# A change to a kernel

A Trainium2 kernel in raw Bass. Each change is traced through the code before it is run; then its result is given, and at the end why.

## The inputs

From the reference program:

~~~python
D_MODEL = 1024
BATCH = 1
SEQ = 1024
DEPTH = 2
RET_HEADS = 4
RET_DK = 128
RET_DV = 256
RET_CHUNK = 128
RET_THETA = 10000.0
DIL_HEADS = 8
DIL_HD = 64
DIL_PAIRS = ((128, 1), (512, 4), (2048, 16))
DIL_BLOCK = 128
ROPE_THETA = 500000.0
ROPE_DIMS = DIL_HD // 4
GDN_HEADS = 8
GDN_DK = 128
GDN_DV = 128
GDN_CHUNK = 64
GDN_CONV = 4
D_FF = 2816
FFN_CONV = 3
DN_ALPHA = (2.0 * DEPTH) ** 0.25
DN_BETA = (8.0 * DEPTH) ** -0.25
EPS = 1e-5
N_EVEN = (DEPTH + 1) // 2
N_ODD = DEPTH // 2
RET_QK_W = RET_HEADS * RET_DK
RET_V_W = RET_HEADS * RET_DV
DIL_W = DIL_HEADS * DIL_HD
EV_IN = 2 * RET_QK_W + 2 * RET_V_W + 3 * DIL_W
EV_MIX = RET_V_W + DIL_W
GDN_W = GDN_HEADS * GDN_DK
OD_IN = 4 * GDN_W + 2 * GDN_HEADS
kernel_name = "hybrid_retention_dilated_gdn_deepnorm"
F32 = jnp.float32
_drawn_inputs = setup_inputs
def setup_inputs(seed: int = 0) -> dict:
    key = jax.random.key(seed)
    ks = jax.random.split(key, 20)
    nrm = lambda kk, shape, scale: jax.random.normal(kk, shape, F32) * scale
    x = nrm(ks[0], (BATCH, SEQ, D_MODEL), 1.0)
    start = jax.random.randint(ks[1], (BATCH, 1), 0, 4096, dtype=jnp.int32)
    positions = start + jnp.arange(SEQ, dtype=jnp.int32)[None, :]
    ev_w_in = nrm(ks[2], (N_EVEN, D_MODEL, EV_IN), D_MODEL ** -0.5)
    ev_w_out = nrm(ks[3], (N_EVEN, EV_MIX, D_MODEL), EV_MIX ** -0.5 * DN_BETA)
    od_w_in = nrm(ks[4], (N_ODD, D_MODEL, OD_IN), D_MODEL ** -0.5)
    od_conv_w = nrm(ks[5], (N_ODD, GDN_CONV, 3 * GDN_W), GDN_CONV ** -0.5)
    od_a_log = jnp.log(jax.random.uniform(ks[6], (N_ODD, GDN_HEADS), F32, 1.0, 16.0))
    dt = jnp.exp(jax.random.uniform(ks[7], (N_ODD, GDN_HEADS), F32, math.log(1e-3), math.log(1e-1)))
    od_dt_bias = dt + jnp.log(-jnp.expm1(-dt))
    od_norm_w = 1.0 + nrm(ks[8], (N_ODD, GDN_DV), 0.02)
    od_w_out = nrm(ks[9], (N_ODD, GDN_W, D_MODEL), GDN_W ** -0.5 * DN_BETA)
    ffn_w_up = nrm(ks[10], (DEPTH, D_MODEL, 2 * D_FF), D_MODEL ** -0.5)
    ffn_conv_w = nrm(ks[11], (DEPTH, FFN_CONV, 2 * D_FF), FFN_CONV ** -0.5)
    ffn_conv_b = nrm(ks[12], (DEPTH, 2 * D_FF), 0.01)
    ffn_w_down = nrm(ks[13], (DEPTH, D_FF, D_MODEL), D_FF ** -0.5 * DN_BETA)
    ln1_g = 1.0 + nrm(ks[14], (DEPTH, D_MODEL), 0.02)
    ln1_b = nrm(ks[15], (DEPTH, D_MODEL), 0.01)
    ln2_g = 1.0 + nrm(ks[16], (DEPTH, D_MODEL), 0.02)
    ln2_b = nrm(ks[17], (DEPTH, D_MODEL), 0.01)
    return {"x": x, "positions": positions, "ev_w_in": ev_w_in, "ev_w_out": ev_w_out,
            "od_w_in": od_w_in, "od_conv_w": od_conv_w, "od_a_log": od_a_log,
            "od_dt_bias": od_dt_bias, "od_norm_w": od_norm_w, "od_w_out": od_w_out,
            "ffn_w_up": ffn_w_up, "ffn_conv_w": ffn_conv_w, "ffn_conv_b": ffn_conv_b,
            "ffn_w_down": ffn_w_down, "ln1_g": ln1_g, "ln1_b": ln1_b,
            "ln2_g": ln2_g, "ln2_b": ln2_b}
def setup_inputs(seed=0):
    import zlib
    import numpy as np
    out = dict(_drawn_inputs(seed))
    spreads = {}
    factors = {'od_norm_w': 24.525, 'ffn_conv_b': 8.0, 'ln1_b': 3.571, 'ln2_b': 3.768}
    for name, (base, spread) in spreads.items():
        noise = np.random.default_rng([zlib.crc32(name.encode()), seed]).standard_normal(out[name].shape)
        drawn = base * np.exp(spread * noise) if base else spread * noise
        out[name] = __import__('jax').numpy.asarray(drawn.astype(out[name].dtype))
    for name, factor in factors.items():
        out[name] = (out[name] * factor).astype(out[name].dtype)
    return out
~~~

## The kernel

This version passes the check below. Parts that the changes do not touch are left out, as marked.

~~~python
from contextlib import ExitStack
import numpy as np
import concourse.bass as bass
import concourse.mybir as mybir
from concourse.alu_op_type import AluOpType as ALU
P = 128
SEQ = 1024
D = 1024
TT = SEQ // P
KD = D // P
NB = 512
HALF_T = TT // 2
HALF = SEQ // 2
RET_HEADS, RET_DK, RET_DV = 4, 128, 256
# ... lines 15 to 23 left out
KF = D_FF // P
# ... lines 25 to 34 left out
class Scope:
# ... lines 36 to 38 left out
    def sbuf(self, name, shape, dt=F32, side=None):
        return self.ctx.enter_context(self.nc.sbuf_tensor(f"{self.prefix}_{name}", shape, dt, side=side))
    def psum(self, name, shape, dt=F32):
        return self.ctx.enter_context(self.nc.psum_tensor(f"{self.prefix}_{name}", shape, dt))
# ... lines 43 to 45 left out
    def clear(self):
        if self.sems:
            self.nc.clear_and_free_semaphores(self.sems)
# ... lines 49 to 54 stand in the diff
    def run(self, name, eng):
        if name in self.steps:
            self.steps[name](eng)
class Ahead:
    def __init__(self, sc, name, place, cuts, sources, n_in):
        self.place, self.sources = place, sources
        self.w_in = [sc.sem(f"{name}_w_in{s}") for s in range(n_in)]
        self.hi_ready = sc.sem(f"{name}_hi_ready")
# ... lines 63 to 69 left out
    def split_hi(self, act):
# ... lines 71 to 73 left out
        for cut in self.cuts:
            act.copy(hi[:, cut], raw[:, cut]).then_inc(self.hi_ready, 1)
    def split_lo(self, dve):
        hi, lo, raw = self.place
        for i, cut in enumerate(self.cuts):
            dve.wait_ge(self.hi_ready, i + 1)
            dve.tensor_tensor(lo[:, cut], raw[:, cut], f32(hi[:, cut]), ALU.subtract).then_inc(self.lo_ready, 1)
class AheadRows:
# ... lines 82 to 87 left out
    def split_hi(self, act):
        for s in range(2):
            act.wait_ge(self.a_in[s], 16)
            act.copy(self.hi[:, s], self.raw[:, s]).then_inc(self.weights.hi_ready, 1)
    def split_lo(self, dve):
        for s in range(2):
            dve.wait_ge(self.weights.hi_ready, s + 3)
# ... lines 95 to 100 left out
        self.rstd, self.power, self.ident, self.out, self.hi, self.raw = rstd, power, ident, out, hi, raw
        self.last = TT - 1
    def attach(self, sc, places):
        self.places = places
# ... lines 105 to 108 left out
        self.stored = sc.sem("late_stored")
# ... lines 110 to 157 left out
class FirstChunk:
    def __init__(self, nc, top, spare, below):
        W = RET_HEADS * RET_DK
# ... lines 161 to 168 left out
        self.factor = spare[:, 0:2 * RET_HEADS]
# ... lines 170 to 176 left out
    def load_factor(self, sp, factor):
        sp.dma_start(self.factor, factor).then_inc(self.consts_in, 16)
# ... lines 179 to 191 left out
    def sines(self, pool, sin):
        sn = sin[:, 0:1, 0:ROT_A].broadcast_to([P, 2 * RET_HEADS, ROT_A])
# ... lines 194 to 201 left out
    def scale(self, pool):
        pool.wait_ge(self.consts_in, 16)
        pool.wait_ge(self.rot_done, 2)
# ... lines 205 to 211 stand in the diff
        if places:
            w_hi, w_lo = ([place[part].rearrange("p (k n) -> p k n", n=NB) for place in places] for part in range(2))
# ... lines 214 to 218 left out
        acc = sc.psum("acc", [P, 2, HALF_T, NB])
        w_in = first.w_in if first else [sc.sem(f"w_in{s}") for s in range(2)]
        hi_ready = first.hi_ready if first else sc.sem("hi_ready")
        lo_ready = first.lo_ready if first else sc.sem("lo_ready")
        w_used = sc.sem("w_used")
        half_done = sc.sem("half_done")
        acc_free = sc.sem("acc_free")
        open_end = stored is not None
        stored = stored or [sc.sem(f"stored{s}") for s in range(2)]
        KH = KD // 2
        if x_dram is not None:
            x_raw = sc.sbuf("x_raw", [P, KD, SEQ])
# ... lines 231 to 240 left out
        def _(sp):
# ... lines 242 to 246 left out
            def load_x(h, k):
                sp.dma_start(x_raw[:, k, half(h)], x_dram[:, k, half(h)]).then_inc(x_in[h][k], 16)
# ... lines 249 to 306 left out
        def _(dve):
# ... lines 308 to 311 left out
            def split_lo(n, with_x=False, done=0):
                for k in range(done, KD):
                    dve.wait_ge(hi_ready, KD * n + k + 1)
                    dve.tensor_tensor(at(w_lo, k), w_raw[:, k], f32(at(w_hi, k)), ALU.subtract).then_inc(lo_ready, 1)
# ... lines 316 to 333 left out
        def _(pe):
            def products(n, first_tile):
                for h in range(2):
                    if first_tile and h == 1 and other:
                        other.run("pe_halfway", pe)
                    pe.wait_ge(acc_free, 2 * n + h + 1)
                    for k in range(KD):
# ... lines 341 to 344 left out
                        for t in range(HALF_T):
# ... lines 346 to 348 left out
                            mm = pe.matmul(acc[:, h, t], xlo[:, k, tok], at(w_hi, k),
# ... lines 350 to 357 left out
                            other.run("pe_between", pe)
            pe.sem_inc(w_used, KD)
# ... lines 360 to 366 stand in the diff
    PLAIN = KD
    with ExitStack() as ctx:
        sc = Scope(nc, ctx, name)
# ... lines 370 to 372 left out
        with ExitStack() as shared:
            x_raw = Scope(nc, shared, name).sbuf("x_raw", [P, KD, SEQ])
# ... lines 375 to 377 left out
        acc = sc.psum("acc", [P, 2, HALF_T, NB])
# ... lines 379 to 383 left out
        hi_ready, lo_ready = sc.sem("hi_ready"), sc.sem("lo_ready")
# ... lines 385 to 388 left out
        added = sc.sem("added")
# ... lines 390 to 402 left out
        def banks(g, i):
            return acc[:, (g + i) % 2]
# ... lines 405 to 412 left out
        def _(sp):
# ... lines 414 to 435 left out
            for g in range(GROUPS):
# ... lines 437 to 459 left out
                sp.wait_ge(added, 3 * HALF_T * g + 3 * HALF_T)
# ... lines 461 to 464 left out
        def _(pe):
# ... lines 466 to 477 left out
            def room(g, i, t):
# ... lines 479 to 482 left out
                if i == 0 and g > 0:
                    pe.wait_ge(added, 3 * HALF_T * (g - 1) + 2 * HALF_T + t + 1)
# ... lines 485 to 488 left out
                if i in (3, 5):
                    pe.wait_ge(added, 3 * HALF_T * g + (i // 2 - 1) * HALF_T + t + 1)
            def product(g, i):
# ... lines 492 to 495 left out
                for t in range(HALF_T):
                    room(g, i, t)
                    tok = slice(t * P, (t + 1) * P)
                    for k in range(KH):
# ... lines 500 to 502 left out
                        to, wh, wl = banks(g, i)[:, t], w_hi[:, p % 2, k], w_lo[:, p % 2, k]
                        pe.matmul(to, hi[:, tok], wh, start=(opens and k == 0), stop=False, skip_group_check=not opens)
# ... lines 505 to 516 stand in the diff
                act.wait_ge(x_in[h][k], 16)
                act.copy(xhi[:, k, toks[h]], x_raw[:, k, toks[h]]).then_inc(x_hi_ready, 1)
            def split_sum(k, n):
# ... lines 520 to 523 left out
            def split_hi(g, i):
# ... lines 525 to 535 left out
                for k in range(KH):
                    act.copy(w_hi[:, p % 2, k], source(i)[:, k]).then_inc(hi_ready, 1)
            def keep(g, i):
# ... lines 539 to 549 left out
                for t in range(HALF_T):
                    act.wait_ge(prod_done, HALF_T * p + t + 1)
                    act.copy((u2 if i == 2 else stage)[:, t], banks(g, i)[:, t]).then_inc(copied, 1)
            for k in range(KD):
                if k % KH == 0:
                    act.wait_ge(w_in[k // KH], 16)
                act.copy(w_hi[:, k // KH, k % KH], raw_left[:, k // KH, k % KH]).then_inc(hi_ready, 1)
# ... lines 557 to 584 left out
        def _(dve):
# ... lines 586 to 619 left out
            def add(g, i):
                p = ORDER * g + i
                for t in range(HALF_T):
                    if i == 1:
                        kept, made, side = stage, ORDER * g + 1, 1
                        dve.wait_ge(copied, 4 * HALF_T * g + t + 1)
                    elif i == 4:
                        kept, made, side = stage, ORDER * g + 3, 3
                        dve.wait_ge(copied, 4 * HALF_T * g + 2 * HALF_T + t + 1)
                    else:
                        kept, made, side = u2, ORDER * g + 5, 5
                        dve.wait_ge(copied, 4 * HALF_T * g + HALF_T + t + 1)
                    dve.wait_ge(prod_done, HALF_T * made + t + 1)
                    dve.tensor_tensor(kept[:, t], kept[:, t], banks(g, side)[:, t], ALU.add).then_inc(added, 1)
            for k in range(KD):
                dve.wait_ge(hi_ready, k + 1)
# ... lines 636 to 671 left out
            dve.wait_ge(left_stored, 16 * GROUPS)
            chunk.rotate(dve)
        @block.gpsimd
        def _(pool):
# ... lines 676 to 682 stand in the diff
    LAST = KF - 1
    with ExitStack() as ctx:
        sc = Scope(nc, ctx, kept.prefix + "_tiles")
        c, conv, h = (x_raw[:, 2 * n:2 * n + 2] for n in range(3))
        sums = x_raw[:, 6:8].rearrange("p a (k n) -> p (a k) n", n=P).rearrange("p (i k) n -> p i k n", k=KH)
        taps = kept.sbuf("taps", [P, KF, 2, FFN_CONV + 1])
        kept.sbuf("align", [P, 16])
# ... lines 690 to 692 left out
        acc = sc.psum("acc", [P, 2, 2, SEQ])
# ... lines 694 to 704 left out
        hi_done, lo_done = sc.sem("hi_done"), sc.sem("lo_done")
        prod_done = sc.sem("prod_done")
        u1_done, u2_done, u3_done, u4_done = (sc.sem(f"u{n}_done") for n in range(1, 5))
        c11_done, c12_done, c21_done, c22_done = (kept.sem(f"c{e}_done") for e in (11, 12, 21, 22))
        tap_done = kept.sem("tap_done")
        tap_added = kept.sem("tap_added")
        gate_done = kept.sem("gate_done")
        up_done = kept.sem("up_done")
        h_done = kept.sem("h_done")
        SUMMED = (2, 1, 3)
        W = KF - PLAIN
# ... lines 716 to 731 left out
        def result(m, i):
            return bank[:, (ORDER * m + i) % 8]
# ... lines 734 to 797 left out
        def _(pe):
# ... lines 799 to 812 left out
            def product(m, i):
# ... lines 814 to 822 left out
                if i == 2 and m > 0:
                    pe.wait_ge(u2_done, m)
# ... lines 825 to 843 left out
            for f in range(2):
                if f == 1 and late:
                    late.wait_hi_copied(pe)
                for g in range(2):
                    if f == 0 and g == 1 and late:
                        late.turn(pe, TT - 2)
                    for k in range(KD):
                        if f == 0 and g == 1 and k == KH + 1 and late:
                            late.turn(pe, TT - 1)
                        for ww in (whole_hi, whole_lo):
                            pe.matmul(acc[:, 0, g, toks[f]], ww[0][:, g, k], xhi[:, k, toks[f]],
                                      start=(k == 0 and ww is whole_hi), stop=False)
            for g in range(2):
                for f in range(2):
                    pe.wait_ge(x_lo_done, 2 * f + 2)
                    for k in range(KD):
                        mm = pe.matmul(acc[:, 0, g, toks[f]], whole_hi[0][:, g, k], xlo[:, k, toks[f]], start=False,
                                       stop=(k == KD - 1))
                mm.then_inc(whole_done, 1)
            whole(1, [(g, 1, range(KH)) for g in range(2)]
                  + [(0, 0, range(KD)), (0, 1, range(KH, KD)), (1, 0, range(KD)), (1, 1, range(KH, KD))])
# ... lines 865 to 870 stand in the diff
                for g in range(2):
                    act.wait_ge(whole_done, 2 * j + g + 1)
# ... lines 873 to 879 left out
                    act.copy(c[:, g], acc[:, j, g]).then_inc(evicted, 1)
# ... lines 881 to 883 left out
            def first_difference_hi(k):
                act.wait_ge(t_summed, 4 * k + 4)
                act.copy(xhi[:, k, toks[1]], piece(0, k)).then_inc(t_hi_done, 1)
# ... lines 887 to 896 left out
            def keep_first(m):
# ... lines 898 to 900 left out
                act.copy(u1[:], result(m, 0)).then_inc(u1_done, 1)
# ... lines 902 to 904 left out
            act.copy(whole_hi[1], w_raw[:, 1]).then_inc(first_hi, 1)
# ... lines 906 to 1093 left out
def project_out(nc, name, a, k_tiles, w, resid, gain, bias, ident, out, hi=None, place=None,
                first=None, following=None, rows=None, a_stored=None, lead=None, raw=None, spread=False, more=None):
    with ExitStack() as ctx:
        sc = Scope(nc, ctx, name)
        w_raw = sc.sbuf("w_raw", [P, 2, D])
# ... lines 1099 to 1123 left out
        acc = sc.psum("acc", [P, HALF_T, 2, NB])
# ... lines 1125 to 1128 left out
        hi_ready = first.hi_ready if first else sc.sem("hi_ready")
# ... lines 1130 to 1145 left out
        stored = sc.sem("stored")
# ... lines 1147 to 1172 left out
        def beside(t):
# ... lines 1174 to 1185 left out
        def _(sp):
# ... lines 1187 to 1235 left out
            sp.wait_ge(stored, 16 * (OWN - 1 if more else TT))
        @block.scalar
        def _(act):
            if lead:
                lead.run("scalar", act)
            if first and not rows:
                for s in range(2):
                    act.wait_ge(step_done, s + 1)
                    act.copy(a_hi[:, s], a_part(s, s, 0)).then_inc(hi_ready, 1)
            for hf in range(2):
                with act.Fori(1 if first and hf == 0 else 0, KP - hf * ENDING // 2) as i:
                    for s in range(2):
# ... lines 1248 to 1251 left out
                        act.copy(a_hi[:, s], a_part(2 * i + s, s, hf)).then_inc(hi_ready, 1)
                        act.wait_ge(w_in[s], 16 * (hf * KP + i) + 16)
                        act.copy(w_hi[:, s], w_raw[:, s]).then_inc(hi_ready, 1)
            for e in range(ENDING):
                if e in (0, 3):
                    act.wait_ge(step_done, 2 * k_tiles - ENDING + 1 + e // 2)
                a_from, w_from, a_landed, w_landed, count = raws(e)
                if a_landed:
                    act.wait_ge(a_landed, count)
                act.copy(parts(e)[0], a_from).then_inc(hi_ready, 1)
                act.wait_ge(w_landed, count)
                act.copy(parts(e)[2], w_from).then_inc(hi_ready, 1)
# ... lines 1264 to 1277 left out
                    act.copy(hi[:, :, t * P:(t + 1) * P], turned_ps(PLACE[t] if more else t))
                    act.copy(raw[:, :, t * P:(t + 1) * P], turned_ps(PLACE[t] if more else t)).then_inc(raw_copied, 1)
# ... lines 1280 to 1285 stand in the diff
                else:
                    pe.wait_ge(lo_ready, 2 * step + 6)
                for t in range(HALF_T):
# ... lines 1289 to 1291 left out
                    for aa, ww in ((a_hi, w_hi), (a_hi, w_lo), (a_lo, w_hi)):
                        for n in range(2):
                            mm = pe.matmul(acc[:, t, n], aa[:, s, tok], ww[:, s, n * NB:(n + 1) * NB],
# ... lines 1295 to 1462 left out
def project_heads(nc, name, a, w, resid, gain, bias, ident, out, hi, raw, place, first, following, held, a_held):
# ... lines 1464 to 1467 left out
    with ExitStack() as ctx:
        sc = Scope(nc, ctx, name)
        w_raw = sc.sbuf("w_raw", [P, 2, D])
# ... lines 1471 to 1482 left out
        acc = sc.psum("acc", [P, HALF_T, 2, NB])
# ... lines 1484 to 1498 left out
        stored = sc.sem("stored")
# ... lines 1500 to 1513 left out
        def _(sp):
            def load_w(i):
                if i >= 2:
                    sp.wait_ge(w_lo_done, i - 1)
                sp.dma_start(w_raw[:, i % 2], w[loads[i]]).then_inc(w_in[i % 2], 16)
# ... lines 1519 to 1531 left out
            for t in range(OWN - 1):
                sp.wait_ge(finished, t + 1)
                sp.dma_start(out[t * P:(t + 1) * P, :], y[:, t]).then_inc(stored, 16)
            sp.wait_ge(stored, 16 * (OWN - 1))
        @block.scalar
        def _(act):
# ... lines 1538 to 1543 left out
            def split_w(step):
                i = step - 2
                act.wait_ge(w_in[i % 2], 16 * (i // 2 + 1))
                act.copy(weights(step)[0], w_raw[:, i % 2]).then_inc(w_hi_done, 1)
            def hold_a(e):
                act.copy(a_held_hi[:, e], a[:, ENDING + e, HALF:SEQ]).then_inc(held_hi_done, 1)
            for step in range(STEPS):
# ... lines 1551 to 1556 left out
                if step == 6:
                    following.split_hi(act)
            for t in range(EARLY):
                act.wait_ge(turned, t + 1)
                act.copy(hi[:, :, t * P:(t + 1) * P], turned_ps(t))
# ... lines 1562 to 1567 stand in the diff
                    pe.wait_ge(first.lo_ready, step + 1)
                else:
                    pe.wait_ge(w_lo_done, step - 1)
# ... lines 1571 to 1684 left out
ROT = ROT_A + ROT_B
# ... lines 1686 to 1694 left out
def rotary_tables(sc, positions, inv_freq, cos, sin):
# ... lines 1696 to 1707 left out
    count = [0]
# ... lines 1709 to 1766 left out
def retention(nc, hp, hp_stored, mask_dram, chunk_decay, ident, cos, sin, a, dil_q, dil_k, chunk):
    H, W = RET_HEADS, RET_HEADS * RET_DK
# ... lines 1769 to 1772 left out
    with ExitStack() as ctx:
        sc = Scope(nc, ctx, "ret")
        chunk.place(sc)
        qk, prod, vg, scaled, factor = chunk.qk, chunk.prod, chunk.vg, chunk.scaled, chunk.factor
# ... lines 1777 to 1791 left out
        t_ps = bank[:, 0:3].rearrange("p b n -> p (b n)").rearrange("p (h t) -> p h t", t=P)
# ... lines 1793 to 1798 left out
        dq_turned, dq_copied = sc.sem("dq_turned"), sc.sem("dq_copied")
# ... lines 1800 to 1813 left out
        y_done = sc.sem("y_done")
        y_turned = sc.sem("y_turned")
        y_copied = sc.sem("y_copied")
# ... lines 1817 to 1929 left out
        def _(pe):
# ... lines 1931 to 1934 left out
            def output(n):
                pe.wait_ge(y_done, 8 + 4 * n + 4)
                for c in range(2 * H):
# ... lines 1938 to 1943 stand in the diff
                for h in range(2 * H):
                    pe.transpose(t_ps[:, h], rot[s][:, h], ident[:])
                pe.wait_ge(scaled_done, 2 + n + 1)
                for h in range(H):
                    mm = pe.transpose(t_ps[:, 2 * H + h], scaled[:, h], ident[:])
# ... lines 1949 to 1956 left out
                pe.wait_ge(masked, 1 + n)
                pe.wait_ge(dk_copied, n)
# ... lines 1959 to 1964 stand in the diff
                mm.then_inc(dq_turned, 1)
                if prev:
                    output(n - 1)
                pe.wait_ge(masked, 1 + n + 1)
                for c in range(NBH // 4):
                    mm = pe.transpose(s_ps[:, c], small[:, s, (NBH // 4 + c) * P:(NBH // 4 + c + 1) * P], ident[:])
                mm.then_inc(dk_turned, 1)
                pe.wait_ge(y_done, 8 + 4 * n)
                for h in range(H):
                    v = vg[:, s, h * RET_DV:(h + 1) * RET_DV]
                    pe.matmul(o_ps[:, h], feat[:, 2 * H + h], state[:, s, h], start=True, stop=False)
# ... lines 1976 to 1982 stand in the diff
            act.sem_inc(y_copied, 2)
            act.sem_inc(gate_ready, 1)
            for part in range(3):
                act.wait_ge(hp_stored[part], hp_stores[part])
            def output(n):
                act.wait_ge(y_turned, 1 + n + 1)
                act.copy(a[:, 0:2 * H, ds(n * P, P)], t_ps[:, 0:2 * H]).then_inc(y_copied, 1)
            def body(n, s, prev, one, two):
                act.wait_ge(vg_in[s], 8 * (n - s) + 16)
                act.wait_ge(y_done, 4 * n + 4)
                act.activation(gate[:, s].rearrange("p h e -> p (h e)"), vg[:, s, H * RET_DV:2 * H * RET_DV],
                               ACT.Silu).then_inc(gate_ready, 1)
                act.wait_ge(turned, 2 + n + 1)
                act.copy(feat[:], t_ps).then_inc(feat_ready, 1)
                act.wait_ge(dq_turned, n + 1)
                act.mul(dil_q[:, :, ds(n * P, P)], t_ps[:, 2 * H:3 * H], DIL_HD ** -0.5).then_inc(dq_copied, 1)
# ... lines 1999 to 2002 left out
                if two:
                    act.wait_ge(cos_done, 2 * n + 2)
                    act.wait_ge(sin_done, 2 * n + 2)
                    act.dma_start(qk[:, s], hp[ds((n + 2) * P, P), 0:2 * W]).then_inc(qk_in[s], 16)
# ... lines 2007 to 2038 left out
def dilated(nc, hp, masks, ident, parts, q_t, k_t, a):
    V0 = RET_IN + 2 * DIL_W
    H, K0 = DIL_HEADS, RET_HEADS * RET_DV // P
# ... lines 2042 to 2044 left out
    with ExitStack() as ctx:
        sc = Scope(nc, ctx, "dil")
# ... lines 2047 to 2064 left out
        pt_ps = bank[:, 6:8].rearrange("p b (h t) -> p (b h) t", t=P)
        y_ps = [bank[:, (t + 2) % 8].rearrange("p (c t) -> p c t", t=P) for t in range(TT)]
        v_in = [sc.sem(f"v_in{s}") for s in range(4)]
        stored = [sc.sem(f"stored{s}") for s in range(2)]
# ... lines 2069 to 2090 left out
        y_done = sc.sem("y_done")
        y_turned = sc.sem("y_turned")
        y_copied = sc.sem("y_copied")
# ... lines 2094 to 2117 left out
        def _(sp):
# ... lines 2119 to 2125 left out
            def gather(place, c, t0, t1):
                for s in range(2):
                    sp.wait_ge(stored[s], 16 * (place + 1) * (TT // 2))
# ... lines 2129 to 2151 left out
        def _(pe):
# ... lines 2153 to 2166 left out
            def turn_probs(u, high):
                for h in range(H // 2):
                    for b in range(0 if has_before(u) else 1, 2):
# ... lines 2170 to 2176 stand in the diff
                if u > 0:
                    pe.wait_ge(high_copied, u)
# ... lines 2179 to 2193 left out
                        pe.matmul(o_ps[:, h], probs_t[:, 2 * h], v_window(u - 1, h), start=True, stop=False)
                    mm = pe.matmul(o_ps[:, h], probs_t[:, 2 * h + 1], v_window(u, h), start=not has_before(u), stop=True)
# ... lines 2196 to 2204 stand in the diff
                mm.then_inc(y_turned, 1)
        @block.scalar
        def _(act):
            def exps(u, high):
                for h in range(H // 2 * high, H // 2 * (high + 1)):
                    if h % 4 == 0:
# ... lines 2211 to 2213 left out
            def copy_probs(u, high):
                act.wait_ge(pt_high if high else pt_low, u + 1)
                half = slice(H, 2 * H) if high else slice(0, H)
                act.copy(own(probs_t[:, half], has_before(u)), own(pt_ps, has_before(u))
# ... lines 2218 to 2232 left out
            for t in range(0, TT, 2):
                act.wait_ge(y_turned, t + 1)
                act.copy(a[:, K0:K0 + KC, t * P:(t + 1) * P], y_ps[t]).then_inc(y_copied, 1)
# ... lines 2236 to 2323 left out
def conv_tokens(nc, name, xhi, xlo, x_raw, w_raw, w, taps_dram, ident, n_tiles, feat, out, sumsq, first, places, following, quarter, stored, late=None):
    QK, Q = 2 * GDN_HEADS, GDN_HEADS
    KH = KD // 2
    PLAIN = 2
    ORDER = 7
    BANKS = 6
    PAIRS = n_tiles // 2
    W = PAIRS - PLAIN
    LAST = PAIRS - 1
    SUMMED = (2, 1, 3)
    with ExitStack() as ctx:
        sc = Scope(nc, ctx, name)
        c, conv, rows = (x_raw[:, 2 * n:2 * n + 2] for n in range(3))
        rows = rows.rearrange("p s (t n) -> p s t n", n=P)
# ... lines 2338 to 2357 left out
        hi_done, lo_done = sc.sem("hi_done"), sc.sem("lo_done")
        prod_done = sc.sem("prod_done")
        u1_done, u2_done, u3_done, u4_done = (sc.sem(f"u{n}_done") for n in range(1, 5))
        c11_done, c12_done, c21_done, c22_done = (sc.sem(f"c{e}_done") for e in (11, 12, 21, 22))
# ... lines 2362 to 2369 left out
        quarter_stored, quarter_in, quarter_hi = (sc.sem(f"quarter_{n}") for n in ("stored", "in", "hi"))
# ... lines 2371 to 2389 left out
        def result(m, i):
            return bank[:, (ORDER * m + i + 2) % BANKS]
# ... lines 2392 to 2397 left out
        def _(sp):
            def load_raw(j):
                sp.dma_start(w_raw[:, j % 2], w[2 * j:2 * j + 2].rearrange("g p k n -> p g k n")).then_inc(raw_in[j % 2], 16)
# ... lines 2401 to 2404 left out
            if not late:
                sp.dma_start(quarter, x_raw[:, chunks[0], toks[1]]).then_inc(quarter_stored, 16)
            load_raw(1)
            sp.dma_start(taps[:], taps_dram).then_inc(taps_in, 16)
            load_raw(2)
            if late:
                late.store(sp)
                late.wait_copied(sp)
                sp.dma_start(quarter, x_raw[:, chunks[0], toks[1]]).then_inc(quarter_stored, 16)
# ... lines 2414 to 2417 left out
            for m in range(W):
                for j in range(2 * m + 2, 2 * m + 4):
                    store_feat(j)
                if m + 2 < W:
                    sp.wait_ge(lo_done, ORDER * (m + 1))
                    load_raw(m + 4)
            sp.wait_ge(lo_done, ORDER * W)
            sp.wait_ge(quarter_stored, 16)
            sp.dma_start(again, quarter).then_inc(quarter_in, 16)
            sp.wait_ge(prod_done, ORDER * (W - 1) + 3)
            following.load(sp)
# ... lines 2429 to 2431 left out
        def _(pe):
            def whole_part(j, g, f, ks, opening, last):
                for k in ks:
                    for ww, xx in ((whole_hi, xhi), (whole_hi, xlo), (whole_lo, xhi)):
                        mm = pe.matmul(whole(j, g, f), ww[j][:, g, k], xx[:, k, toks[f]],
                                       start=(opening and k == ks[0] and ww is whole_hi and xx is xhi),
# ... lines 2438 to 2446 stand in the diff
                    pe.wait_ge(u4_done, m)
                if m > 0 and i == 2:
# ... lines 2449 to 2454 left out
                if m > 0 and i == 5:
                    pe.wait_ge(c21_done, m)
# ... lines 2457 to 2508 left out
            for m in range(W):
                for i in range(ORDER):
                    product(m, i)
                    if m == 0 and i == 1:
                        turn_tile(1)
                    if i == 3:
# ... lines 2515 to 2522 stand in the diff
                act.wait_ge(whole_done, 2 * j + g + 1)
                if j == 0:
# ... lines 2525 to 2532 left out
            def first_difference_hi(k):
                act.wait_ge(t_summed, 4 * k + 4)
                act.copy(xhi[:, k, toks[1]], piece(0, k)).then_inc(t_hi_done, 1)
# ... lines 2536 to 2545 left out
            def keep_first(m):
# ... lines 2547 to 2549 left out
                act.copy(u1[:], result(m, 0)).then_inc(u1_done, 1)
            def last_tap(j, g):
# ... lines 2552 to 2557 left out
                else:
                    act.wait_ge(c22_done, j - PLAIN + 1)
                    act.wait_ge(c21_done, j - PLAIN + 1)
# ... lines 2561 to 2787 left out
def project_decay(sc, lent, xhi, xlo, w_dram, a_log, dt_bias, upper, ident, gates, sumsq, gc_rows):
    H = GDN_HEADS
    beta, g, gc, exp_rest, exp_all, c, cc, k_len, q_eps = gates
    w_raw = sc.sbuf("w_raw", [P, KD, 2 * H])
# ... lines 2792 to 2797 left out
    rows = sc.sbuf("rows", [2 * H, SEQ])
# ... lines 2799 to 2801 left out
    acc = lent[0][:, 0:TT * 2 * H].rearrange("p (t h) -> p t h", t=TT)
# ... lines 2803 to 2868 left out
    def gate_steps(dve):
        count = [0]
# ... lines 2871 to 2913 left out
BLK = P // 2
def delta_constants():
# ... lines 2916 to 2918 left out
    first = -((r // 2 == j // 2) & (r < j)).astype(np.float32)
# ... lines 2920 to 2925 left out
def delta_rule(nc, feat, kv, gc_rows, gate_dram, norm_w, first_dram, joins_dram, upper, ident, gates, gate_stored, kv_stored, a, following):
    H = GDN_HEADS
# ... lines 2928 to 2932 left out
    with ExitStack() as ctx:
        sc = Scope(nc, ctx, "gdn")
# ... lines 2935 to 2961 left out
        first = sc.sbuf("first", [P, 2, BLK])
# ... lines 2963 to 2969 left out
        fours = [bank[:, i].rearrange("p (h t) -> p h t", t=P) for i in range(8)]
        halves = bank[:].rearrange("p b (e h t) -> p b e h t", h=HG, t=BLK)
        t_ps, d_ps, e_ps, first_ps = ([halves[:, b + q, e] for q in range(2)] for b, e in ((0, 0), (2, 0), (2, 1), (2, 1)))
# ... lines 2973 to 2980 left out
        gc_in = [sc.sem(f"gc_in{s}") for s in range(2)]
# ... lines 2982 to 2996 left out
        o_done, y_copied = sc.sem("o_done"), sc.sem("y_copied")
        o_squared, o_summed, o_norm_step = sc.sem("o_squared"), sc.sem("o_summed"), sc.sem("o_norm_step")
        weighted, gated_done, y_done = sc.sem("weighted"), sc.sem("gated_done"), sc.sem("y_done")
# ... lines 3000 to 3056 left out
        def _(pe):
# ... lines 3058 to 3130 left out
            def outputs(n, q):
# ... lines 3132 to 3137 left out
                else:
                    pe.wait_ge(y_copied, 2 * (n - 1) + q + 1)
# ... lines 3140 to 3151 left out
            def turn_out(n):
                pe.wait_ge(y_done, H * (n + 1))
# ... lines 3154 to 3159 left out
                for h in range(H):
                    mm = pe.transpose(c_both[:, h], gated[:, h], ident[:])
                mm.then_inc(y_turned, 1)
            def key_values(n, q):
                pe.wait_ge(k_d_done, H * (n + 1))
                pe.wait_ge(v_copied, 2 * n + q + 1)
                pe.wait_ge(attn_done, 2 * (n + 1) + q + 1)
# ... lines 3167 to 3176 stand in the diff
            for n in range(TT):
                more = n + 1 < TT
# ... lines 3179 to 3209 left out
                if more:
                    for q in range(2):
# ... lines 3212 to 3218 stand in the diff
                s = m % 2
                act.wait_ge(gc_in[s], 16 * (m // 2) + 16)
# ... lines 3221 to 3227 left out
            def copy_y(n):
                for q in range(2):
# ... lines 3230 to 3233 left out
                    act.copy(group(y, q), d4_ps[q]).then_inc(y_copied, 1)
                act.wait_ge(y_copied, 2 * n + 2)
# ... lines 3236 to 3253 left out
            def finish_outputs(n):
                act.wait_ge(gated_done, n + 1)
                act.wait_ge(o_norm_step, 2 * n + 2)
                for h in range(H):
                    act.activation(gated[:, h], gated[:, h], ACT.Copy, scale=o_norm[:, h:h + 1]).then_inc(y_done, 1)
# ... lines 3259 to 3476 left out
def build(nc, t, out):
# ... lines 3478 to 3491 left out
        sc = Scope(nc, ctx, name)
# ... lines 3493 to 3502 left out
        sc = Scope(nc, ctx, name)
# ... lines 3504 to 3511 left out
        sc = Scope(nc, ctx, name)
# ... lines 3513 to 3516 left out
    def up_weights(ctx, name):
        with ExitStack() as shared:
            w_raw = Scope(nc, shared, name).sbuf("w_raw", [P, 2, 2, KD, P])
        with ExitStack() as shared:
            a_held = [Scope(nc, shared, name).sbuf(f"a_{part}_held", [P, KD // 2, HALF], F32R) for part in ("hi", "lo")]
        sc = Scope(nc, ctx, name)
# ... lines 3523 to 3528 left out
    with ExitStack() as top_ctx:
# ... lines 3530 to 3534 left out
        gate_stored = [top.sem(f"gate_stored{s}") for s in range(2)]
        kv_stored = [top.sem(f"kv_stored{s}") for s in range(2)]
        hp_stored = [top.sem(f"hp_stored{s}") for s in range(3)]
        h_stored = [[top.sem(f"h{layer}_stored{s}") for s in range(2)] for layer in range(2)]
        ident = top.sbuf("ident", [P, P])
        upper = top.sbuf("upper", [P, P])
        load_constants(nc, [(ident, t["ident"]), (upper, t["upper"])])
# ... lines 3542 to 3544 left out
        with ExitStack() as inner:
            tables = Scope(nc, inner, "even_rot")
            cos = tables.sbuf("cos", [P, TT, ROT], side="right")
            sin = tables.sbuf("sin", [P, TT, ROT], side="right")
            with ExitStack() as even_x_ctx:
# ... lines 3550 to 3556 stand in the diff
            w_raw, split, _ = up_weights(ctx, "ffn0")
            turned_ctx = ctx.enter_context(ExitStack())
# ... lines 3559 to 3561 left out
            retention(nc, hp, hp_stored, t["ret_mask"], chunk_decay, ident, cos, sin, mixed, dil_q, dil_k, chunk)
        dilated(nc, hp, t["dil_masks"], ident, parts, dil_q, dil_k, mixed)
        turned_ctx.close()
        one, two = weight_place(places_ctx, "one"), weight_place(places_ctx, "two")
        up_first = first_up(top, "ffn0_up", t["ffn_up0"], two)
        hi, lo, more = split_operand(x_ctx, "ffn0_x", True)
        late = project_out(nc, "even_out", mixed, EV_MIX // P, k_rows(t["ev_w_out"]), t["x"],
                           t["ln1_g"][0:1], t["ln1_b"][0:1], ident, x1, hi, place=one, following=up_first,
                           raw=mixed[:, 0:KD], more=more)
        down_first = first_rows(top, "ffn0_down", t["ffn_down0"], two)
# ... lines 3572 to 3578 stand in the diff
            qkv_first = Ahead(top, "odd_qkv", one, 2, [t["od_w_qkv"][j].rearrange("p k n -> p (k n)") for j in range(2)], 2)
            gate_first = Ahead(top, "odd_gate", one, KD // 2,
                               [t["od_w_gate"][0, :, 0:KD // 2].rearrange("p k n -> p (k n)")], 2)
            late = project_out(nc, "ffn0_down", None, KF, k_rows(t["ffn_down0"]), x1, t["ln2_g"][0:1], t["ln2_b"][0:1],
                               ident, x2, x2_hi, place=two, first=down_first, following=qkv_first,
                               rows=rows, a_stored=h_stored[0], lead=rest, raw=mixed[:, 0:KD], more=more)
            conv_tokens(nc, "odd_qkv", x2_hi, x2_lo, mixed[:, 0:KD], w_raw, t["od_w_qkv"], t["od_taps"], ident, 3 * GDN_W // P,
                        feat, kv, sumsq, qkv_first, (one, two), gate_first, quarter, kv_stored, late)
            ctx.close()
# ... lines 3588 to 3594 stand in the diff
        mixed = Scope(nc, top_ctx, "odd").sbuf("mixed", [P, KD, SEQ])
        delta_rule(nc, feat, kv, gc_rows, gate, t["od_norm_w"], t["delta_first"], t["delta_joins"], upper, ident,
                   gates, gate_stored, kv_stored, mixed, out_first)
        w_raw, split, a_held = up_weights(top_ctx, "ffn1")
        two = weight_place(top_ctx, "four")
        up_first = first_up(top, "ffn1_up", t["ffn_up1"], two)
        x_ctx = top_ctx.enter_context(ExitStack())
        hi, lo, held = held_operand(x_ctx, "ffn1_x")
        late = project_heads(nc, "odd_out", mixed, k_rows(t["od_w_out"]), x2, t["ln1_g"][1:2], t["ln1_b"][1:2],
                             ident, x3, hi, mixed, one, out_first, up_first, held, a_held)
        down_first = first_rows(top, "ffn1_down", t["ffn_down1"], two)
# ... lines 3606 to 3612 stand in the diff
def load_constants(nc, pairs):
    with ExitStack() as ctx:
        loaded = Scope(nc, ctx, "const").sem("loaded")
# ... lines 3616 to 3652 left out
def kernel(**inputs):
# ... lines 3654 to 3662 left out
    result = run_bass_kernel_spmd(nc, [feeds], core_ids=[0])
    return result.results[0]["out_y"].reshape(1, SEQ, D)
~~~

## The check

Each version is built for the chip and then run in the instruction-level simulator with its race detector on. The run must end, and the outputs must be finite and agree with the reference within bounds. A version can fail by a data race, a semaphore race, a deadlock, NaN or inf, wrong values, a read of memory that it has not written, or a refusal by the build. The simulator fills memory that was never written with NaN and refuses most reads of bytes that still belong to an earlier tile.

## Change 1, to the kernel above

~~~diff
--- before.py
+++ after.py
@@ -49,6 +49,9 @@
             self.nc.all_engine_barrier()
 def f32(ap):
     return ap.bitcast(F32)
+def keep_busy(pe, to, ident, count):
+    for _ in range(count):
+        pe.matmul(to, ident[:], ident[:], start=True, stop=True)
 class Beside:
     def __init__(self, **steps):
         self.steps = steps
@@ -205,7 +208,7 @@
         pool.tensor_tensor(self.scaled[:], self.rot0[:], self.factor.unsqueeze(2).broadcast_to([P, 2 * RET_HEADS, RET_DK]),
                            ALU.mult).then_inc(self.scaled_done, 1)
 def project_tokens(nc, name, xhi, xlo, w, n_tiles, out, x_dram=None, beside=None, func=ACT.Copy,
-                   stored=None, first=None, places=None):
+                   stored=None, first=None, places=None, ident=None):
     with ExitStack() as ctx:
         sc = Scope(nc, ctx, name)
         w_raw = sc.sbuf("w_raw", [P, KD, NB])
@@ -360,7 +363,9 @@
             products(0, True)
             with pe.Fori(1, n_tiles) as n:
                 products(n, False)
-def project_pairs(nc, name, xhi, xlo, w, n_tiles, out, x_dram, beside, stored, chunk, factor, cos, sin):
+            pe.wait_ge(acc_free, 2 * n_tiles + 1)
+            keep_busy(pe, acc[:, 0, 0, 0:P], ident, 14)
+def project_pairs(nc, name, xhi, xlo, w, n_tiles, out, x_dram, beside, stored, chunk, factor, cos, sin, ident):
     KH = KD // 2
     ORDER = 7
     GROUPS = (n_tiles - 1) // 2
@@ -505,12 +510,17 @@
                         pe.matmul(to, hi[:, tok], wl, start=False, stop=False, skip_group_check=not opens)
                         mm = pe.matmul(to, lo[:, tok], wh, start=False, stop=(k == KH - 1), skip_group_check=not opens)
                     mm.then_inc(prod_done, 1)
+            keep_busy(pe, acc[:, 1, 3, 0:P], ident, 40)
+            pe.wait_ge(hi_ready, 1)
+            keep_busy(pe, acc[:, 1, 3, 0:P], ident, 8)
             for h in range(2):
                 for k in range(KD):
                     plain(h, k)
             for g in range(GROUPS):
                 for i in range(ORDER):
                     product(g, i)
+            pe.wait_ge(added, 3 * HALF_T * GROUPS)
+            keep_busy(pe, banks(GROUPS - 1, ORDER - 2)[:, 3, 0:P], ident, 11)
         @block.scalar
         def _(act):
             def split_x(h, k):
@@ -676,7 +686,7 @@
             pool.wait_ge(lo_ready, PLAIN + KH * (ORDER * GROUPS - 1))
             chunk.sines(pool, sin)
             chunk.scale(pool)
-def ffn_up(nc, kept, xhi, xlo, x_raw, w_raw, w, taps_dram, h_dram, h_stored, first, places, following, rows, late=None):
+def ffn_up(nc, kept, xhi, xlo, x_raw, w_raw, w, taps_dram, h_dram, h_stored, first, places, following, rows, ident, late=None):
     KH = KD // 2
     PLAIN = 2
     ORDER = 7
@@ -865,6 +875,8 @@
             for m in range(W):
                 for i in range(ORDER):
                     product(m, i)
+            pe.wait_ge(c21_done, W - 1)
+            keep_busy(pe, result(W, 0)[:, 0:P], ident, 12)
         @block.scalar
         def _(act):
             def evict(j):
@@ -1280,6 +1292,10 @@
         @block.tensor
         def _(pe):
             pe.sem_inc(step_done, 2)
+            if not first:
+                keep_busy(pe, acc[:, HALF_T - 1, 1, 0:P], ident, 48)
+                pe.wait_ge(hi_ready, 2)
+                keep_busy(pe, acc[:, HALF_T - 1, 1, 0:P], ident, 8)
             def products(step, s, hf, opening, last):
                 if first and opening and hf == 0:
                     pe.wait_ge(lo_ready, 7)
@@ -1562,6 +1578,7 @@
                 act.copy(raw[:, :, t * P:(t + 1) * P], turned_ps(t)).then_inc(raw_copied, 1)
         @block.tensor
         def _(pe):
+            keep_busy(pe, acc[:, HALF_T - 1, 1, 0:P], ident, 8)
             def operands_ready(step):
                 pe.wait_ge(a_lo_done, step + 1)
                 if step < 2:
@@ -1938,6 +1955,8 @@
                     mm = pe.transpose(t_ps[:, c], y[:, c // 2, (c % 2) * P:(c % 2 + 1) * P], ident[:])
                 mm.then_inc(y_turned, 1)
             def body(n, s, prev, one, two):
+                if not prev:
+                    keep_busy(pe, t_ps[:, 0], ident, 4)
                 pe.wait_ge(rot_done, 2 + 2 * n + 2)
                 pe.wait_ge(y_copied, n + 1)
                 pe.wait_ge(dq_copied, n)
@@ -1959,6 +1978,8 @@
                 for h in range(H):
                     mm = pe.matmul(s_ps[:, h], feat[:, H + h], feat[:, h], start=True, stop=True)
                 mm.then_inc(scores_done, 1)
+                if not prev:
+                    keep_busy(pe, t_ps[:, 2 * H], ident, 14)
                 pe.wait_ge(qk_rot, 2 + 2 * n + 2)
                 for c in range(NBH // 4):
                     mm = pe.transpose(t_ps[:, 2 * H + c], small[:, s, c * P:(c + 1) * P], ident[:])
@@ -1976,7 +1997,10 @@
                     mm = pe.matmul(o_ps[:, h], scores[:, h], v, start=False, stop=True)
                 mm.then_inc(o_done, 1)
             by_chunks(pe, body)
+            pe.wait_ge(dq_copied, TT)
+            keep_busy(pe, t_ps[:, 2 * H], ident, 38)
             output(TT - 1)
+            keep_busy(pe, t_ps[:, 2 * H], ident, 8)
         @block.scalar
         def _(act):
             act.sem_inc(squared, 4)
@@ -2170,7 +2194,9 @@
                         mm = pe.transpose(pt_ps[:, 2 * h + b], probs[:, u % 2, high * (H // 2) + h, b * P:(b + 1) * P],
                                           ident[:])
                 mm.then_inc(pt_high if high else pt_low, 1)
+            keep_busy(pe, pt_ps[:, 0], ident, 16)
             score(0)
+            keep_busy(pe, pt_ps[:, 0], ident, 16)
             score(1)
             for u in range(UNITS):
                 pe.wait_ge(exp_done, 8 * u + 4)
@@ -2196,9 +2222,11 @@
                 mm.then_inc(o_done, 1)
             pe.wait_ge(maxed, 8 * UNITS)
             for t in range(TT):
-                pe.wait_ge(y_done, t + 1)
                 if t == TT - 2:
                     pe.wait_ge(o_copied, 2 * UNITS)
+                if t >= TT - 2:
+                    keep_busy(pe, y_ps[TT - 1][:, 0], ident, 36)
+                pe.wait_ge(y_done, t + 1)
                 flat = y[:, t].rearrange("p h e -> p (h e)")
                 for c in range(KC):
                     mm = pe.transpose(y_ps[t][:, c], flat[:, c * P:(c + 1) * P], ident[:])
@@ -2438,9 +2466,13 @@
                                        stop=(last and k == ks[-1] and ww is whole_lo))
                 return mm
             def product(m, i):
-                pe.wait_ge(lo_done, ORDER * m + i + 1)
+                if m > 0 or i > 0:
+                    pe.wait_ge(lo_done, ORDER * m + i + 1)
                 if m == 0 and i < 6:
                     pe.wait_ge(evicted, (2, 2, 3, 3, 4, 4)[i])
+                if m == 0 and i == 0:
+                    keep_busy(pe, result(0, 0)[:, 0:P], ident, 22)
+                    pe.wait_ge(lo_done, 1)
                 if m > 0 and i == 0:
                     pe.wait_ge(u2_done, m)
                 if m > 0 and i == 1:
@@ -2515,8 +2547,11 @@
                         turn_tile(2 * m + 2)
                     if i == 6:
                         turn_tile(2 * m + 3)
+            pe.wait_ge(u2_done, W)
             for g in range(2):
+                keep_busy(pe, result(W, 0)[:, 0:P], ident, (40, 20)[g])
                 turn_tile(2 * LAST + g)
+            keep_busy(pe, result(W, 0)[:, 0:P], ident, 10)
         @block.scalar
         def _(act):
             def evict(j, g):
@@ -3167,10 +3202,14 @@
                 for h in in_group(q):
                     mm = pe.matmul(d4_ps[q][:, h % HG], k_d[:, n % 2, h], v_new[:, h], start=True, stop=True)
                 mm.then_inc(kv_done, 1)
+            keep_busy(pe, fours[0][:, 0], ident, 46)
+            pe.wait_ge(gc_in[0], 16)
+            keep_busy(pe, fours[0][:, 0], ident, 24)
             for q in range(2):
                 kk(0, q)
             for q in range(2):
                 qk(0, q)
+            keep_busy(pe, fours[0][:, 0], ident, 22)
             first_x(0)
             for q in range(2):
                 products_b(0, 1, q)
@@ -3212,7 +3251,9 @@
                         products_b(n + 1, 1, q)
             for q in range(2):
                 outputs(TT - 1, q)
+            keep_busy(pe, fours[0][:, 0], ident, 60)
             turn_out(TT - 1)
+            keep_busy(pe, fours[0][:, 0], ident, 8)
         @block.scalar
         def _(act):
             def decays(m):
@@ -3550,7 +3591,7 @@
                 chunk = FirstChunk(nc, top, spare, 20 * SEQ)
                 x_hi, x_lo = split_operand(even_x_ctx, "even_x")
                 project_pairs(nc, "even_in", x_hi, x_lo, t["ev_w_in"], EV_IN // NB, hp, t["x_turned"],
-                              lambda sc: rotary_tables(sc, t["positions"], t["inv_freq"], cos, sin), hp_stored, chunk, t["ret_factor"], cos, sin)
+                              lambda sc: rotary_tables(sc, t["positions"], t["inv_freq"], cos, sin), hp_stored, chunk, t["ret_factor"], cos, sin, ident)
             with ExitStack() as shared:
                 mixed = Scope(nc, shared, "even").sbuf("mixed", [P, EV_MIX // P, SEQ])
             Scope(nc, ctx, "even").sbuf("x_raw", [P, KD, SEQ])
@@ -3572,7 +3613,7 @@
         rows = AheadRows(top, "ffn0_down", *split, hidden, down_first)
         up = Scope(nc, ctx, "ffn0_up")
         rest = ffn_up(nc, up, hi, lo, mixed[:, 0:KD], w_raw, t["ffn_up0"], t["ffn_taps0"], hidden, h_stored[0], up_first,
-                      (two, one), down_first, rows, late)
+                      (two, one), down_first, rows, ident, late)
         x_ctx.close()
         with ExitStack() as x2_ctx:
             x2_hi, x2_lo, more = split_operand(x2_ctx, "odd_x", True)
@@ -3588,7 +3629,7 @@
             project_tokens(nc, "odd_gate", x2_hi, x2_lo, t["od_w_gate"], GDN_W // NB, gate, None,
                            lambda sc, lent: project_decay(sc, lent, x2_hi, x2_lo, t["od_w_ba"], t["od_a_log"],
                                                           t["od_dt_bias"], upper, ident, gates, sumsq, gc_rows),
-                           ACT.Silu, gate_stored, gate_first, (one, two))
+                           ACT.Silu, gate_stored, gate_first, (one, two), ident)
         places_ctx.close()
         one = weight_place(top_ctx, "three")
         out_first = first_rows(top, "odd_out", t["od_w_out"], one)
@@ -3606,7 +3647,7 @@
         rows = AheadRows(top, "ffn1_down", *split, hidden, down_first)
         up = Scope(nc, top_ctx, "ffn1_up")
         rest = ffn_up(nc, up, hi, lo, mixed, w_raw, t["ffn_up1"], t["ffn_taps1"], hidden, h_stored[1], up_first,
-                      (two, one), down_first, rows, late)
+                      (two, one), down_first, rows, ident, late)
         x_ctx.close()
         project_out(nc, "ffn1_down", None, KF, k_rows(t["ffn_down1"]), x3, t["ln2_g"][1:2], t["ln2_b"][1:2],
                     ident, out, place=two, first=down_first, rows=rows, a_stored=h_stored[1], lead=rest, spread=True)
~~~

### Trace

**Step 1. The hunks in order.**
- New `keep_busy(pe, to, ident, count)`: `ident`ᵀ·`ident` matmuls, start and stop both True, no increment.
- `project_tokens`: new `ident`; at the end, wait `acc_free >= 2 * n_tiles + 1`, then 14 into `acc[:, 0, 0]`.
- `project_pairs`: 40 and 8 into `acc[:, 1, 3]` (bank 7) around `hi_ready >= 1`; at the end, wait `added >= 3 * HALF_T * GROUPS`, then 11.
- `ffn_up`: wait `c21_done >= W - 1`, then 12 into `result(W, 0)`.
- `project_out` without `first`: 48, wait `hi_ready >= 2`, 8, into bank 7. `project_heads`: 8 into bank 7.
- `retention`: `t_ps[:, 0]` and `t_ps[:, 2 * H]` in the first chunk; `t_ps[:, 2 * H]` at the end after `dq_copied >= TT`.
- `dilated`: `pt_ps[:, 0]` early; the `y_done` wait moves below `o_copied`; 36 into `y_ps[7]` at t=6 and t=7.
- `conv_tokens`: the `lo_done` wait of (0,0) moves; fills into `result(0, 0)` and `result(W, 0)`.
- `delta_rule`: `fours[0][:, 0]` in five places, one after `gc_in[0] >= 16`.
- Callers pass `ident`.

**Step 2. Is the new instruction legal?** `ident` is `[P, P]`, already the operand of every transpose. Output is 128 fp32 columns, 512 bytes, inside one 2 KiB bank. Both operands are SBUF and the target is PSUM, as TensorE requires. The Trainium skill's PSUM page says a `first_mm` matmul clears the written-bits of the whole bank on its quadrants, so each site needs a bank with no open group; it also says that two engines in one bank and quadrant at once collide, so each site needs no pending reader anywhere in it either, not just in those 128 columns.

**Step 3. `project_tokens`.** `products` waits `2 * n + h + 1`, so two counts exist before the first tile and half (n, h) adds count 2n+h+3. With n_tiles=2 the last half 0 gives 5, and the wait is `2*2+1 = 5`. Half 0 is evicted while half 1 may still be read; the fill goes to half 0. The wait is reachable, since the total is 6.

**Step 4. `project_pairs`.** Start: bank 7 has no reader yet, and the later plain tile follows in PE order. `hi_ready` is raised by ACT after `w_in` and needs nothing from PE, so no cycle.
End: EV_IN=4608 gives 9 tiles, GROUPS=4. The target is banks(3,5), parity (3+5)%2=0, tile 3. DVE's adds read sides 1, 3 and 5, all of that parity; product 6 has parity 1. Adds count 12 per group, and the wait is 48, which is every add. The last add is (3, third, t=3), reading exactly `banks(g, 5)[:, 3]`. `room` uses the same rule for i=0 of the next group: `3*HALF_T*(g-1) + 2*HALF_T + t + 1`, at g=4, t=3 equal to 48. Exact agreement.

**Step 5. `ffn_up`.** KF=22, W=20. `result(20, 0)` is bank 140%8=4. Its previous user is index 132 = 7·18+6, product (18, 6). Which semaphore frees an i=6 product? In `conv_tokens`, with 6 banks, i=5 of m reuses (m-1, 6) and waits `c21_done, m`, so count m+1 frees (m, 6). For (18,6) that is 19 = W-1. As a check on the numbering, `u2_done, m` stands at i=2 in `ffn_up` and at i=0 in `conv_tokens`, in both cases the reuse of (m-1, 1). The `ffn_up` line for i=0 itself is left out.

**Step 6. `project_out` and `project_heads`.** Only `even_out` passes no `first`. `pe.sem_inc(step_done, 2)` stays ahead of the fill, so ACT's loop is not held by PE. ACT's first trip copies `a_hi` and `w_hi` for s=0, raising `hi_ready` to 2, without needing a product. Bank 7 is opened later by PE products; no reader exists at the start of either block. Eight fills in `project_heads` have no wait and need none.

**Step 7. `retention`.** `t_ps` covers banks 0 to 2; index 8 starts at column 1024, bank 2. The first fill, chunk 0, precedes any transpose. The second follows the score matmuls, which read `feat`; ACT makes it with one `act.copy(feat[:], t_ps)`. The `feat_ready` wait lies in unprinted lines, but the scores consume that copy's output, so `t_ps` has been read by then.
End: ACT's mul reads `t_ps[:, 2 * H:3 * H]` once per chunk, and body n waits `dq_copied, n`; 8 means the last read is over. `output(7)` puts its transposes in indices 0 to 7, banks 0 and 1. The final 8 fills hit bank 2 while ACT reads banks 0 and 1: different banks, no collision.

**Step 8. `dilated`.** `pt_ps[:, 0]` is bank 6, first read after a `turn_probs`. The scores' banks are not printed. For t=6, `y_ps` is bank 0; for t=7, bank 1. Could bank 1 still be read when filled at t=6? The only added wait before banks 0 and 1 is `o_copied, 2 * UNITS`, and the fill stands after it; `maxed` has also been met. The moved `y_done` guards `y`, still read only by the transposes below it. At t=7 bank 1 is refilled before its own transposes, whose readers need the eighth `y_turned`. This does not break.

**Step 9. `conv_tokens`.** `result(0, 0)` is bank 2. Product (0,0) wrote that bank after `evicted >= 2`; the fill keeps that wait, and `lo_done >= 1` still precedes the product's operands. Eviction depends on the whole tiles, not on this product.
End: PAIRS=12, W=10, bank 72%6=0, previous user (9,1), freed by `u2_done, 10`, which is the wait written. `turn_tile`'s bank is unseen; the ring takes 0 to 5 and leaves 6 and 7.

**Step 10. `delta_rule`.** Bank 0 also holds `t_ps` (0, e=0). The first 46 and 24 fills come before any product. `gc_in[0] >= 16` matches ACT's wait for m=0, one load and monotonic. The third fill follows `kk` and `qk` with no wait: is either result in bank 0? Their output lines are left out, as are those of `outputs`, `d4_ps` and `c_both`, which decide the last two fills. The printed layout puts `d_ps`, `e_ps` and `first_ps` in banks 2 and 3 and only `t_ps` in 0 and 1. Nothing printed shows a live reader of bank 0 there, nor excludes one.

**Step 11. Weighing.** Every checkable count equals the next reuse of its bank. The riskiest access is `fours[0][:, 0]` after `qk` and after `outputs(TT - 1, q)`: no wait stands there, and only the printed placement of `t_ps` apart from the banks 2 and 3 tiles supports it. If it failed, it would be as a data race. The forecast is a pass.

Verdict before the run: it passes the check (chance of passing: 80 in 100).

### Result

The version passed the check. It also gave the right result on a Trainium2 chip.

## Why change 1 passed

A near version failed with a semaphore race:

~~~text
SemaphoreRace: PE (I-5529) waits for semaphore $152 dil_y_copied >= 1, which can be met by Activation (I-5890) (incremented it to 1) and also by DVE (I-6603) (incremented it to 5), DVE (I-6605) (incremented it to 6), DVE (I-6607) (incremented it to 7): on hardware the wait may pass after either.
~~~

From that version to this one:

~~~diff
--- before.py
+++ after.py
@@ -2232,6 +2232,4 @@
                     mm = pe.transpose(y_ps[t][:, c], flat[:, c * P:(c + 1) * P], ident[:])
                 mm.then_inc(y_turned, 1)
-            pe.wait_ge(y_copied, 1)
-            keep_busy(pe, y_ps[0][:, 0], ident, 6)
         @block.scalar
         def _(act):
~~~

The most exposed place is the closing loop of `dilated`, where fills go into banks that other engines read. The passing version writes only `y_ps[TT - 1][:, 0]`, which is bank (7 + 2) % 8 = 1, and only at t = 6 and t = 7. Both fills follow `pe.wait_ge(o_copied, 2 * UNITS)`, the wait already used before the last two tiles. As a `y_ps` tile, bank 1 has no reader until the eighth `y_turned`, which PE raises after both fills, so no wait on a copy of it is needed.

The near version added two lines after the loop: `pe.wait_ge(y_copied, 1)` and a fill of `y_ps[0][:, 0]`, bank 2. ACT raises `y_copied` for even t, tile 0 included; the message shows DVE raising the same semaphore. The run counted ACT's increment as 1 and DVE's as 5, 6 and 7, but nothing orders them, so on hardware a DVE increment could meet the wait while ACT still reads bank 2. That bank collision was not run.

The rule comes from the message: a wait must not be one that one engine's increments can meet and another engine's unordered increments can meet as well. Deleting the wait and its fill removes the fault.

The trace in hindsight. The forecast was right. Step 8 decided the riskiest loop: bank 1 and the eighth `y_turned` close it. Step 8's "only added wait" is false: `pe.wait_ge(o_copied, 2 * UNITS)` is an unchanged line, and what the change moves there is `y_done`. The counts 5, 48, 19, 8 and 10 recount correctly. Steps 4 and 6 name ACT as raising `hi_ready`, but no step asked whether a second engine also raises an awaited semaphore, the very matter on which the near version failed; for `acc_free`, `u2_done` and `c21_done` those lines are left out. Steps 7, 8, 9 and 10 rest partly on left-out lines: `feat_ready`, the score banks, `turn_tile`'s bank, and the outputs of `kk`, `qk` and `outputs`. The chip's right result supports step 10's unguarded `fours[0]` fills.

To carry over. When filler matmuls with a new wait are added, check which engines raise the awaited semaphore as well as the count: a wait for 1 on a semaphore that ACT and DVE both raise, with nothing ordering their increments, does not say whose copy is done. A target bank whose earlier readers are known to be done, and whose next reader depends on PE's own later increment, needs no such wait.
